# A change to a kernel

A Trainium2 kernel in raw Bass. Each change is traced through the code before it is run; then its result is given, and at the end why.

## The inputs

From the reference program:

~~~python
D_MODEL = 1024
BATCH = 1
SEQ = 1024
DEPTH = 1
DEC_BATCH = 8
DEC_SEQ = 1
PAST_LEN = 8192
PAGE_SIZE = 128
GLA_HEADS = 4
GLA_DK = 64
GLA_DV = 128
GLA_LOWRANK = 16
GLA_TAU = 16.0
GLA_CHUNK = 64
GLA_QK = GLA_HEADS * GLA_DK
GLA_V = GLA_HEADS * GLA_DV
ML_HEADS = 4
ML_D = 128
ML_CHUNK = 64
ML_W = ML_HEADS * ML_D
S5_GROUP = 16
S5_GROUPS = 32
S5_P = 64
S5_WIDTH = S5_GROUP * S5_GROUPS
MEM_LEN = 256
X_HEADS = 4
X_DH = D_MODEL // X_HEADS
D_FF = 2816
CONV_W = 3
EPS = 1e-6
NEG_BIG = -1e30
IN_SPLIT_SIZES = (GLA_QK, GLA_QK, GLA_V, GLA_V, GLA_LOWRANK,
                  ML_W, ML_W, ML_W, ML_W, ML_HEADS, ML_HEADS,
                  S5_WIDTH, D_MODEL, D_MODEL, D_MODEL)
W_IN_COLS = sum(IN_SPLIT_SIZES)
kernel_name = 'hybrid_gla_mlstm_s5_decoder_step'
~~~

The reference program's inputs, by name, type and shape:

~~~text
x_prompt: float32 [1, 1024, 1024]
x_sample: float32 [8, 1, 1024]
mem_prompt: float32 [1, 256, 1024]
cache_mem_k: float32 [1, 8, 256, 4, 256]
cache_mem_v: float32 [1, 8, 256, 4, 256]
state_gla: float32 [1, 8, 4, 64, 128]
state_mlstm_c: float32 [1, 8, 4, 128, 128]
state_mlstm_n: float32 [1, 8, 4, 128]
state_mlstm_m: float32 [1, 8, 4]
state_s5_re: float32 [1, 8, 32, 64]
state_s5_im: float32 [1, 8, 32, 64]
state_ffn_conv: float32 [1, 8, 2, 5632]
norm_mix: float32 [1, 1024]
w_in: float32 [1, 1024, 7192]
w_gla_alpha: float32 [1, 16, 256]
b_gla_alpha: float32 [1, 256]
gla_head_norm: float32 [1, 512]
b_mlstm_i: float32 [1, 4]
b_mlstm_f: float32 [1, 4]
mlstm_head_norm: float32 [1, 512]
s5_lam_re: float32 [1, 32, 64]
s5_lam_im: float32 [1, 32, 64]
s5_log_dt: float32 [1, 32]
s5_b_re: float32 [1, 32, 64, 16]
s5_b_im: float32 [1, 32, 64, 16]
s5_c_re: float32 [1, 32, 16, 64]
s5_c_im: float32 [1, 32, 16, 64]
s5_d: float32 [1, 512]
s5_w_glu: float32 [1, 512, 512]
w_branch_a: float32 [1, 512, 1024]
w_branch_b: float32 [1, 512, 1024]
w_branch_c: float32 [1, 512, 1024]
w_out: float32 [1, 1024, 1024]
norm_cross: float32 [1, 1024]
norm_mem: float32 [1, 1024]
w_cq: float32 [1, 1024, 1024]
w_ck: float32 [1, 1024, 1024]
w_cv: float32 [1, 1024, 1024]
w_co: float32 [1, 1024, 1024]
norm_ffn: float32 [1, 1024]
w_ffn_up: float32 [1, 1024, 5632]
ffn_conv_w: float32 [1, 3, 5632]
ffn_conv_b: float32 [1, 5632]
w_ffn_down: float32 [1, 2816, 1024]
norm_final: float32 [1024]
~~~

## The kernel

This version passes the check below. Parts that the changes do not touch are left out, as marked.

~~~python
import concourse.bass as bass
from concourse import mybir
from contextlib import ExitStack
import math
import numpy as np
F32 = mybir.dt.float32
F32R = mybir.dt.float32r
U8 = mybir.dt.uint8
ACT = mybir.ActivationFunctionType
ALU = mybir.AluOpType
AX = mybir.AxisListType
D = 1024
T = 1024
B = 8
N = T + B
TG, NTG = 344, 3
KT = D // 128
# ... lines 18 to 23 left out
LEVELS = 8
# ... lines 25 to 47 left out
O_XH = BASE
O_XL = O_XH + KT * N * 4
# ... lines 50 to 53 left out
O_TMP = O_WPL + N * 4
O_RB = O_TMP + 2 * N * 4
# ... lines 56 to 60 left out
ARENA = (229344 - O_ARENA) // 4
# ... lines 62 to 89 left out
def program(nc, I, O):
    ctx = ExitStack()
    with ctx:
# ... lines 93 to 98 left out
        XH = at("XH", [128, KT, N], O_XH, F32R)
        XL = at("XL", [128, KT, N], O_XL, F32R)
# ... lines 101 to 104 left out
        TMP = at("TMP", [128, 2, N], O_TMP)
        RB = at("RB", [128, N], O_RB)
# ... lines 107 to 114 left out
        CF = cst("CF", [128, 4, 128])
        IDENT, MASKNEG, ONES = (CF[:, k, :] for k in (0, 2, 3))
        LVL = cst("LVL", [128, LEVELS, 128], U8, 1)
        SC = cst("SC", [128, 64])
        GAIN = SC[:, 0:40].rearrange("p (a b) -> p a b", b=8)
        BALPHA, GLAN, MLN, S5D = SC[:, 40:42], SC[:, 42:46], SC[:, 46:50], SC[:, 50:54]
        SGN, EPSC, BIF, NSGN = SC[:, 54:55], SC[:, 55:56], SC[:, 56:57], SC[:, 57:58]
        WALPHA = cst("WALPHA", [16, 256])
        NRM = cst("NRM", [128, 16])
        UNIT, MASKR = cst("UNIT", [128, 128], F32R), cst("MASKR", [128, 128], F32R)
        PICK = cst("PICK", [128, 8], F32R)
        def area(name, shape, first, dt=F32):
            assert first + math.prod(shape[1:]) <= ARENA, (name, first + math.prod(shape[1:]), ARENA)
            return at(name, shape, O_ARENA + 4 * first, dt)
        def acc(slot):
            return ps[:, 3 * slot:3 * slot + 3, 0:TG]
        def t3(ap):
            return ap.rearrange("p (a b) -> p a b", b=TG)
        def two(k):
            return ps[:, k:k + 2, :].rearrange("p a (c i) -> p (a c) i", i=128)
        consts_in = sem("consts_in")
        w_loaded = [sem("w_loaded0"), sem("w_loaded1")]
        w_hi, w_lo = sem("w_hi"), sem("w_lo")
        acc_ready, acc_free = sem("acc_ready"), [sem("acc_free0"), sem("acc_free1")]
        sq_ready, norm_dve, norm_pe, norm_act = sem("sq_ready"), sem("norm_dve"), sem("norm_pe"), sem("norm_act")
        norm_tail, norm_rb = sem("norm_tail"), sem("norm_rb")
        xn_ready, xh_ready, xl_ready = sem("xn_ready"), sem("xh_ready"), sem("xl_ready")
        act_step, dve_step = sem("act_step"), sem("dve_step")
        block = ctx.enter_context(nc.Block())
        def evacuated(eng, groups):
            eng.wait_ge(acc_free[0], (groups + 1) // 2)
            eng.wait_ge(acc_free[1], groups // 2)
        def sp_weights(sp):
            def slab(j):
                if j >= 2:
                    sp.wait_ge(w_lo, j - 1)
                sp.dma_start(WRAW[:, j % 2], I["wslabs"][j]).then_inc(w_loaded[j % 2], 16)
            def toeplitz(q):
                sp.wait_ge(s5_zero, 2)
                sp.wait_ge(s5_act, s5_out("gk", q + 1))
                for t in range(8):
                    o_ = 16 * (7 - t)
                    sp.dma_start(TT[0:128 - o_, t, :], GK[o_:128, :]).then_inc(tt_in, 16)
            sp.dma_start(SC[:], I["sc"]).then_inc(sc_in, 16)
            first = FILL_SLAB[-1] + 5
            for j in range(first):
                if j - 4 in FILL_SLAB:
                    g = FILL_SLAB.index(j - 4)
# ... lines 163 to 168 stand in the diff
                            toeplitz(q)
            assert (N_SLABS - first) % 2 == 0 and first % 2 == 1
            with sp.Fori(0, (N_SLABS - first) // 2) as i:
                for s in range(2):
                    sp.wait_ge(w_lo, i * 2 + s + first - 1)
                    src = I["wslabs"][bass.ds(i * 2 + s + first, 1)].rearrange("a p k m -> (a p) k m")
                    sp.dma_start(WRAW[:, (s + 1) % 2], src).then_inc(w_loaded[(s + 1) % 2], 16)
        def act_hi(act, n, slot, loaded, done):
            act.wait_ge(w_loaded[slot], loaded)
            if done is not None:
                act.wait_ge(acc_ready, done)
            nc.scalar.activation(WH[:, slot], WRAW[:, slot], ACT.Copy).then_inc(w_hi, 1)
        def dve_lo(dve, n, slot):
            dve.wait_ge(w_hi, n + 1)
            nc.vector.tensor_tensor(WL[:, slot], WRAW[:, slot], WH[:, slot].bitcast(F32),
                                    ALU.subtract).then_inc(w_lo, 1)
        def split_step(pe, out, slot, xh, xl, w, k, nk):
            for t in range(len(out)):
                pe.matmul(out[t], WH[:, slot, w, :], xh(k, t), start=(k == 0), stop=False)
                pe.matmul(out[t], WH[:, slot, w, :], xl(k, t), start=False, stop=False)
            for t in range(len(out)):
                last = pe.matmul(out[t], WL[:, slot, w, :], xh(k, t), start=False, stop=(k == nk - 1))
            return last
        def split_product(pe, out, slot, xh, xl, k0, nk, step=1):
            for k in range(nk):
                last = split_step(pe, out, slot, xh, xl, k0 + k * step, k, nk)
            return last
        def xh_cols(k, t):
            return XH[:, k, t * TG:(t + 1) * TG]
        def xl_cols(k, t):
            return XL[:, k, t * TG:(t + 1) * TG]
        def banks(slot):
            return [ps[:, 3 * slot + t, 0:TG] for t in range(NTG)]
        fl_ready, fl_free, fl_stored = sem("fl_ready"), sem("fl_free"), sem("fl_stored")
        def staged(g):
            return (STAGE if g < 12 else STAGE2)[:, :]
        def filled(point):
            return sum(k for p, k in FILL[:FILL_AT[point] + 1])
        def fill_bank(g):
            return (g + 1) % 2 if g < 4 else 0
        def pe_fill(pe, point):
            done = filled(point)
            for f in range(done - FILL[FILL_AT[point]][1], done):
                g, k = divmod(f, KT)
                if k == 0:
                    pe.wait_ge(w_lo, FILL_SLAB[g] + 1)
                    if g < 2:
                        evacuated(pe, G_SU + 3 + g)
# ... lines 217 to 226 left out
                act.wait_ge(fl_ready, g + 1)
                if g:
                    act.wait_ge(fl_stored, 16 * g)
                nc.scalar.activation(t3(staged(g)), acc(fill_bank(g)), ACT.Copy, scale=FILL_SCALE[g]).then_inc(fl_free, 1)
                act_hi(act, n + 2, n % 2, 16 * (n // 2 + 2), None)
        def dve_fill(dve, point):
            for g in groups_in(point):
                dve_lo(dve, FILL_SLAB[g] + 2, FILL_SLAB[g] % 2)
        def pe_project(pe, n0, g0, count, xh=None, xl=None):
            xh, xl = xh or xh_cols, xl or xl_cols
            def one(n, free, slot, gslot):
                pe.wait_ge(w_lo, n + 1)
                pe.wait_ge(acc_free[gslot], free)
                split_product(pe, banks(gslot), slot, xh, xl, 0, KT).then_inc(acc_ready, 1)
            if count > 1:
                with pe.Fori(0, count // 2) as i:
                    for s in range(2):
                        one(i * 2 + (n0 + s), i + (g0 + s) // 2, (n0 + s) % 2, (g0 + s) % 2)
            if count % 2:
                one(n0 + count - 1, (g0 + count - 1) // 2, (n0 + count - 1) % 2, (g0 + count - 1) % 2)
        def act_project(act, n0, g0, count, dst, z0, scale=1.0):
            def one(n, g, slot, gslot, z, half):
                act.wait_ge(acc_ready, g + 1)
                nc.scalar.activation(t3(dst[:, bass.ts(z, N)]), acc(gslot), ACT.Copy,
                                     scale=scale).then_inc(acc_free[gslot], 1)
                act_hi(act, n + 2, slot, half, None)
            if count > 1:
                with act.Fori(0, count // 2) as i:
                    for s in range(2):
                        one(i * 2 + (n0 + s), i * 2 + (g0 + s), (n0 + s) % 2, (g0 + s) % 2,
                            i * 2 + (z0 + s), i * 16 + 16 * ((n0 + s) // 2 + 2))
            if count % 2:
                c = count - 1
                one(n0 + c, g0 + c, (n0 + c) % 2, (g0 + c) % 2, z0 + c, 16 * ((n0 + c) // 2 + 2))
        def dve_project(dve, n0, count):
            if count > 1:
                with dve.Fori(0, count // 2) as i:
                    for s in range(2):
                        dve_lo(dve, i * 2 + (n0 + s + 2), (n0 + s) % 2)
            if count % 2:
                dve_lo(dve, n0 + count + 1, (n0 + count - 1) % 2)
        def pe_start(pe, n0, g0, ks, xl):
            for s in range(2):
                n, g = n0 + s, g0 + s
                pe.wait_ge(w_lo, n + 1)
                pe.wait_ge(acc_free[g % 2], g // 2)
                for k in range(KT):
                    if s == 0:
                        pe.wait_ge(xl_ready, KT * ks + k + 1)
# ... lines 276 to 282 stand in the diff
                    pe.wait_ge(acc_free[(g0 + s) % 2], (g0 + s) // 2)
                if s == 0:
                    pe.wait_ge(xl_ready, KT * ks + k + 1)
                last = split_step(pe, banks((g0 + s) % 2), (n0 + s) % 2, xh_cols, xl_cols, k, k, KT)
                if k == KT - 1:
                    last.then_inc(acc_ready, 1)
        SS = GT
        def act_square(act, done, count, tile, slot, width):
            if done is not None:
                act.wait_ge(norm_dve, done)
            nc.scalar.activation(TMP[:, slot, 0:width], tile, ACT.Square).then_inc(sq_ready, 1)
        def dve_sum(dve, count, first, slot, width, before):
            dve.wait_ge(sq_ready, count + 1)
            if first:
                nc.vector.tensor_copy(SS[:, 0:width], TMP[:, slot, 0:width]).then_inc(norm_dve, 1)
            else:
                dve.wait_ge(norm_dve, before)
                nc.vector.tensor_tensor(SS[:, 0:width], SS[:, 0:width], TMP[:, slot, 0:width],
                                        ALU.add).then_inc(norm_dve, 1)
        def act_round(act, k, hi, width, tiles):
            for kt in tiles:
                act.wait_ge(xn_ready, KT * k + kt + 1)
                nc.scalar.activation(hi[:, kt, :], TMP[:, kt % 2, 0:width], ACT.Copy).then_inc(xh_ready, 1)
        def dve_norm_diag(dve, st, k, width):
            cols = 2 if width == MEM else 9
            dve.wait_ge(norm_act, 2 * k + 1)
            st.link(nc.vector.reciprocal(NRM[:, 0:cols], NRM[:, 0:cols]))
            if width == N:
                st.link(nc.vector.tensor_scalar(SS[:, T:N], IDENT[:, 120:128], NRM[:, 8:9], None, ALU.mult))
            c = min(width, T) // 128
            nc.vector.tensor_tensor(SS[:, 0:c * 128].rearrange("p (c i) -> p c i", i=128),
                                    IDENT.unsqueeze(1).to_broadcast([128, c, 128]),
                                    NRM[:, 0:c].unsqueeze(2).to_broadcast([128, c, 128]), ALU.mult).then_inc(norm_dve, 1)
            dve.wait_ge(norm_act, 2 * k + 2)
        def dve_rest(dve, k, kt, width, hi, lo):
            dve.wait_ge(xh_ready, KT * k + kt + 1)
            nc.vector.tensor_tensor(lo[:, kt, :], TMP[:, kt % 2, 0:width], hi[:, kt, :].bitcast(F32),
                                    ALU.subtract).then_inc(xl_ready, 1)
            dve.wait_ge(xl_ready, KT * k + kt + 1)
        MEMT = at("MEMT", [128, KT, MEM], O_XL + 2 * N * 4)
        MEMH = at("MEMH", [128, KT, MEM], O_XL + 6 * N * 4, F32R)
        MEML = at("MEML", [128, KT, MEM], O_XH + 6 * N * 4, F32R)
        LVLIN = at("LVLIN", [128, LEVELS, 128], O_XH + 2 * N * 4)
        sc_in, mem_half = sem("sc_in"), sem("mem_half")
        MEMK = area("MEMK", [128, KT, MEM], 0)
        MEMV = area("MEMV", [128, 2, D], 2048)
        XIN = area("XIN", [128, KT, N], ARENA - KT * N)
        mem_in, x_in, mem_kv_out = sem("mem_in"), sem("x_in"), sem("mem_kv_out")
        v_step = sem("v_step")
        def pool_load_first(pool):
# ... lines 333 to 343 stand in the diff
            act.dma_start(O["mem_v"], MEMV[:]).then_inc(mem_kv_out, 16)
        def act_load_first(act):
            act.dma_start(MEMT[:, 0:4], I["memT"][:, 0:4]).then_inc(mem_half, 16)
        def act_mem(act):
            def raised(k):
                nc.scalar.activation(MEMH[:, k, :], MEMT[:, k, :], ACT.Copy, scale=GAIN[:, 1, k:k + 1]).then_inc(xh_ready, 1)
# ... lines 350 to 357 stand in the diff
                    act.wait_ge(acc_ready, ready)
                if step is not None:
                    act.wait_ge(v_step, step)
                act_hi(act, None, n % 2, 16 * (n // 2 + 1), None)
            def values_out(f):
                for mt in range(2):
                    last = nc.scalar.activation(MEMV[:, mt, 512 * f:512 * f + 512], ps[:, 2 + 2 * f + mt, :], ACT.Copy,
                                                scale=NRM[:, 12 + mt:13 + mt])
                last.then_inc(acc_free[f], 1)
            act.wait_ge(sc_in, 16)
            act.wait_ge(mem_half, 16)
            raised(0)
            hi(0)
            for k in range(1, KT):
                if k == 4:
                    act.wait_ge(mem_in, 48)
                raised(k)
            hi(1)
            nc.scalar.activation(W(0), SPAR[:, 2, :], ACT.Exp).then_inc(s5_exp, 1)
            for k in range(4):
                square(k)
            hi(2, 1)
            for k in range(4, KT):
                square(k)
            hi(3, 2)
            act.wait_ge(s5_red, 1)
            nc.scalar.activation(W(1), W(4), ACT.Exp).then_inc(s5_exp, 1)
            nc.scalar.activation(W(2), W(5), ACT.Sin).then_inc(s5_exp, 1)
            nc.scalar.activation(W(3), W(5), ACT.Sin, scale=0.5).then_inc(s5_exp, 1)
            act.wait_ge(norm_pe, 1)
            nc.scalar.activation(NRM[:, 12:14], ps[:, 6, 0:2], ACT.Sqrt, bias=EPSC, scale=1.0 / D).then_inc(norm_act, 1)
# ... lines 389 to 414 stand in the diff
                nc.vector.scalar_tensor_tensor(out=MEML[:, k, :], in0=MEMT[:, k, :], scalar=GAIN[:, 1, k:k + 1],
                                               in1=MEMH[:, k, :].bitcast(F32), op0=ALU.mult, op1=ALU.subtract).then_inc(xl_ready, 1)
            def total(k):
                dve_sum(dve, k, k == 0, k % 2, MEM, k)
            def total_x(k):
                dve_sum(dve, KT + k, k == 0, k % 2, N, 9 + k)
            def keys_out(g):
                dve.wait_ge(acc_ready, g + 1)
                nc.vector.tensor_tensor(MEMK[:, g, :], ps[:, g % 6, 0:MEM], RB[:, 0:MEM], ALU.mult).then_inc(acc_free[g % 2], 1)
            def lo(n):
                dve_lo(dve, n, n % 2)
            def root_inverse(first, count):
                st.link(nc.vector.reciprocal(NRM[:, first:first + count], NRM[:, first:first + count]))
            def diagonals(first, count):
                return nc.vector.tensor_tensor(SS[:, 0:count * 128].rearrange("p (c i) -> p c i", i=128),
                                               IDENT.unsqueeze(1).to_broadcast([128, count, 128]),
                                               NRM[:, first:first + count].unsqueeze(2).to_broadcast([128, count, 128]),
                                               ALU.mult)
            dve.wait_ge(sc_in, 16)
            dve.wait_ge(mem_half, 16)
            rest(0)
            lo(0)
            for k in range(1, KT):
                if k == 4:
                    dve.wait_ge(mem_in, 48)
                rest(k)
            lo(1)
            for k in range(4):
                total(k)
            lo(2)
            for k in range(4, KT):
                total(k)
            lo(3)
            dve.wait_ge(norm_act, 1)
            root_inverse(12, 2)
            diagonals(12, 2).then_inc(norm_dve, 1)
            lo(4)
# ... lines 452 to 486 stand in the diff
                if g >= 6:
                    pe.wait_ge(acc_free[g % 2], (g - 6) // 2 + 1)
                for k in range(KT):
                    if g == 0:
                        pe.wait_ge(xl_ready, k + 1)
                    last = split_step(pe, [ps[:, g % 6, 0:MEM]], g % 2, lambda k, t: MEMH[:, k, :],
                                      lambda k, t: MEML[:, k, :], k, k, KT)
                last.then_inc(acc_ready, 1)
            def columns(bank, cols):
                for c, first in enumerate(cols):
                    last = pe.matmul(ps[:, bank, c:c + 1], SS[:, first:first + 128], ONES[:, 0:1], start=True, stop=True)
                last.then_inc(norm_pe, 1)
            for g in range(3):
                keys(g)
            pe.wait_ge(mem_in, 48)
            pe.wait_ge(norm_dve, 8)
            columns(6, (0, 128))
            keys(3)
            pe.wait_ge(norm_dve, 9)
            pe.matmul(ps[:, 7, 0:MEM], ONES, SS[:, 0:MEM], start=True, stop=True).then_inc(norm_pe, 1)
            for g in range(4, KT):
                keys(g)
            def wide(w, s, kk):
                return w[:, s, 4 * kk:4 * kk + 4, :].rearrange("p a m -> p (a m)")
            for f in range(2):
                pe.wait_ge(acc_free[0], 2 + f)
                pe.wait_ge(acc_free[1], 2 + f)
                for j in range(4 * f, 4 * f + 4):
                    pe.wait_ge(w_lo, SL_CV + j + 1)
                    s = j % 2
                    for kk in range(2):
                        k = 2 * (j % 4) + kk
                        for mt in range(2):
                            out = ps[:, 2 + 2 * f + mt, :]
                            c = slice(mt * 128, mt * 128 + 128)
                            pe.matmul(out, MEMH[:, k, c], wide(WH, s, kk), start=(k == 0), stop=False)
# ... lines 523 to 532 stand in the diff
                        for t in range(NTG):
                            last = pe.matmul(ps[:, t, 0:TG], ONES, SS[:, t * TG:(t + 1) * TG], start=True, stop=True)
                        last.then_inc(norm_pe, 1)
        SU = area("SU", [128, 4 * N], 0)
        SUT = SU[:, :].rearrange("p (q n) -> p q n", n=N)
        def act_mix_in(act):
            act_project(act, SL_SPECIAL, G_SPECIAL, 1, GT, 0)
            act.wait_ge(mem_kv_out, 32)
            act_project(act, SL_SU, G_SU, 4, SU, 0)
        def dve_mix_in(dve, st):
            dve_project(dve, SL_SPECIAL, 1)
            dve_project(dve, SL_SU, 4)
        def pe_mix_in(pe):
            pe_first(pe, SL_SPECIAL, G_SPECIAL, 1)
            pe_project(pe, SL_SU + 1, G_SU + 1, 3)
        pos = [4 * N]
        def nxt(name, shape):
            t = area(name, shape, pos[0])
            pos[0] += (math.prod(shape[1:]) + 7) // 8 * 8
            return t
        SPAR = nxt("SPAR", [128, 3, 32])
        USS = at("USS", [8, 8, 8, 16], O_ARENA + 4 * pos[0])
        SB, SCC = nxt("SB", [128, 2, 32, 16]), nxt("SCC", [128, 2, 32, 16])
        H0 = nxt("H0", [128, 2, 32, 8])
        BB, IBB = nxt("BB", [128, 32, 16]), nxt("IBB", [128, 32, 16])
        PW, PWD = nxt("PW", [128, 2, 32, 9]), nxt("PWD", [128, 2, 32, 8])
        WP = nxt("WP", [128, 15, 32])
        XP = nxt("XP", [128, 8, 8, 16])
        RC = (nxt("RC0", [128, 8, 128]), at("RC1", [128, 8, 128], O_RB))
        RS = (nxt("RS0", [128, 8, 128]), at("RS1", [128, 8, 128], O_ROWS))
        OT = (nxt("OT0", [128, 8, 9, 16]), nxt("OT1", [128, 8, 9, 16]))
        assert pos[0] - 1152 <= ARENA - KT * N
        USU, U = nxt("USU", [128, 8, 128]), nxt("U", [128, 8, 128])
        UG = USU[:, :, :].rearrange("p g (j c) -> p g j c", c=16)
        EP = USU
        BT1 = nxt("BT1", [128, 8, 128])
        TT, HST = nxt("TT", [128, 8, 128]), nxt("HST", [128, 8, 128])
        GK = nxt("GK", [128, 128])
        US, HN = nxt("US", [128, 8, 8]), nxt("HN", [128, 8, 8])
        SOUT, USS2 = nxt("SOUT", [128, 32, 9]), nxt("USS2", [8, 128])
        STAGE = nxt("STAGE", [128, N])
        W32 = at("W32", [128, 32, 32], O_ROWS)
        SCR = at("SCR", [128, 1024], O_WPL)
        T4 = at("T4", [128, 2, 8, 128], O_TMP)
        pool_step = sem("pool_step")
        s5_in, s5_exp, s5_red = sem("s5_in"), sem("s5_exp"), sem("s5_red")
        s5_tables = sem("s5_tables")
        s5_act = sem("s5_act")
        s5_out = counts("tok0", "tok", "decay", "gk", "u", "bt", "st", "su", "swap0", "swap", "y0", "y", "ys")
        s5_zero = sem("s5_zero")
# ... lines 583 to 587 left out
        W = lambda k: W32[:, k, :] if k < 17 else WP[:, k - 17, :]
        def pool_s5_prepare(pool, st):
            L = st.link
            tt = lambda o_, a, b_, op: L(nc.gpsimd.tensor_tensor(o_, a, b_, op))
            M, AD, SU_ = ALU.mult, ALU.add, ALU.subtract
# ... lines 593 to 605 left out
            nc.gpsimd.tensor_scalar(W(5), W(6), 3.1415925, -3.1415925, ALU.min, ALU.max).then_inc(s5_red, 1)
            pool.wait_ge(s5_red, 1)
# ... lines 608 to 628 left out
            nc.gpsimd.tensor_tensor(W(11), W(11), W(12), AD).then_inc(s5_red, 1)
            pool.wait_ge(s5_zero, 1)
# ... lines 631 to 638 left out
            pool.wait_ge(s5_in, 48)
            L(nc.gpsimd.tensor_scalar(SB[:, 1], SB[:, 1], NSGN, None, M))
            L(nc.gpsimd.tensor_scalar(SCC[:, 0], SCC[:, 0], SGN, None, M))
            L(nc.gpsimd.tensor_scalar(H0[:, 1], H0[:, 1], NSGN, None, M))
# ... lines 643 to 645 left out
            tt(BB[:, :, :], SB[:, 0], fr, M)
            tt(t5, SB[:, 1], fi, M)
            tt(BB[:, :, :], BB[:, :, :], t5, AD)
            tt(IBB[:, :, :], SB[:, 1], fr, M)
            tt(t5, SB[:, 0], fi, M)
# ... lines 651 to 665 left out
        def pool_s5_tables(pool, st, q):
            tt = lambda o_, a, b_, op: st.link(nc.gpsimd.tensor_tensor(o_, a, b_, op))
            M, AD, SU_ = ALU.mult, ALU.add, ALU.subtract
# ... lines 669 to 687 left out
            for half in range(2):
# ... lines 689 to 691 left out
                tt(ot[:, o4, :, :], SCC[:, 0, g4, :].unsqueeze(2).to_broadcast(sh9),
                   PW[:, 0, g4, :].unsqueeze(3).to_broadcast(sh9), M)
                tt(t9, SCC[:, 1, g4, :].unsqueeze(2).to_broadcast(sh9),
# ... lines 695 to 714 left out
        def act_s5(act):
            act_fill(act, "w")
            for q in range(4):
# ... lines 718 to 726 left out
                else:
                    act.wait_ge(s5_zero, 3)
# ... lines 729 to 771 left out
        def dve_s5(dve, st):
            L = st.link
            tt = lambda o_, a, b_, op: L(nc.vector.tensor_tensor(o_, a, b_, op))
            M, AD, SU_ = ALU.mult, ALU.add, ALU.subtract
            nc.vector.memset(TT[:, :, :], 0.0).then_inc(s5_zero, 1)
            nc.vector.memset(HST[:, :, 0:1], 0.0).then_inc(s5_zero, 1)
            dve.wait_ge(s5_zero, 3)
            dve_fill(dve, "w")
            for q in range(4):
# ... lines 781 to 795 left out
                nc.vector.tensor_tensor_scan(flat(EP[:, :, :]), flat(HST[:, :, :]), flat(T4[:, 0]), 0.0,
                                             ALU.mult, ALU.add).then_inc(s5_scan, 1)
# ... lines 798 to 810 left out
                h0, ih0 = H0[:, 0, gs, :], H0[:, 1, gs, :]
# ... lines 812 to 919 left out
        def act_glu(act):
            def hi(q):
                nc.scalar.activation(SUH[:, q, :], SUT[:, q, :], ACT.Copy).then_inc(glu_hi, 1)
            act.wait_ge(s5_done, 4)
            act.wait_ge(glu_in, 3)
            hi(0)
            act_fill(act, "s3g")
            hi(1)
            hi(2)
            nc.scalar.activation(SUT[:, 3, :], SUT[:, 3, :], ACT.Gelu_apprx_tanh).then_inc(glu_in, 1)
            act.wait_ge(glu_in, 4)
            hi(3)
            for m in range(4):
# ... lines 933 to 935 left out
                nc.scalar.activation(t3(TMP[:, m % 2, :]), acc((GR_GLU + m) % 2), ACT.Sigmoid).then_inc(glu_sig, 1)
# ... lines 937 to 945 left out
        def dve_glu(dve):
            dve.wait_ge(glu_in, 4)
            for m in range(4):
                dve.wait_ge(glu_sig, m + 1)
                dve.sem_inc(acc_free[(GR_GLU + m) % 2], 1)
                nc.vector.tensor_tensor(SUT[:, m, :], SUT[:, m, :], TMP[:, m % 2, :], ALU.mult).then_inc(glu_out, 1)
# ... lines 952 to 962 left out
        def act_headnorm_square(act, tiles):
            nc.scalar.activation(TMP[:, 0, 0:4 * B].rearrange("p (h b) -> p h b", b=B), tiles[:, :, T:N],
                                 ACT.Square).then_inc(hn_sq, 1)
        def act_headnorm_root(act, k):
            act.wait_ge(hn_sum, k + 1)
            nc.scalar.activation(RB[:, 0:4 * B], ps[:, 6, 0:4 * B], ACT.Sqrt, bias=EPSC, scale=1.0 / 128).then_inc(hn_rms, 1)
        def pe_headnorm(pe, k):
            pe.wait_ge(hn_sq, k + 1)
            pe.matmul(ps[:, 6, 0:4 * B], ONES, TMP[:, 0, 0:4 * B], start=True, stop=True).then_inc(hn_sum, 1)
        def dve_headnorm(dve, st, k, tiles, gain):
            dve.wait_ge(hn_rms, k + 1)
            st.link(nc.vector.reciprocal(RB[:, 0:4 * B], RB[:, 0:4 * B]))
            for h in range(4):
                o_ = tiles[:, h, T:N]
                nc.vector.scalar_tensor_tensor(out=o_, in0=o_, scalar=gain[:, h:h + 1], in1=RB[:, B * h:B * h + B],
                                               op0=ALU.mult, op1=ALU.mult).then_inc(hn_done, 1)
# ... lines 979 to 1039 left out
        def act_mlstm(act, st):
# ... lines 1041 to 1055 left out
            for h in range(4):
# ... lines 1057 to 1064 left out
                for c in range(NCH):
                    nc.scalar.activation(TMP[:, 0, chunk(c)], two(3)[:, c, :], ACT.Exp,
# ... lines 1067 to 1075 left out
                nc.scalar.activation(TMP[:, 0, 0:T].rearrange("p (c i) -> p c i", i=128), KE[:, :, :],
# ... lines 1077 to 1087 left out
        def dve_mlstm_rows(dve, st):
            L = st.link
            M, AD = ALU.mult, ALU.add
# ... lines 1091 to 1095 left out
        def dve_mlstm(dve, st):
            L = st.link
            tt = lambda o_, a, b_, op: L(nc.vector.tensor_tensor(o_, a, b_, op))
            M, AD, SU_ = ALU.mult, ALU.add, ALU.subtract
# ... lines 1100 to 1145 left out
            for h in range(4):
# ... lines 1147 to 1151 left out
                nc.vector.tensor_tensor(ST[:, :, :], c8(TMP[:, 0, 0:T]), two(5), M).then_inc(ml_dve, 1)
# ... lines 1153 to 1178 left out
                L(nc.vector.reciprocal(DEN[:, 0, :], DEN[:, 0, :]))
# ... lines 1180 to 1187 left out
                nc.vector.tensor_reduce(DEN[:, 1, :], c8(TMP[:, 0, 0:T]), AX.X, AD).then_inc(ml_dve, 1)
                dve.wait_ge(ml_rt, h + 1)
                L(nc.vector.reciprocal(DEN[:, 2, :], DEN[:, 2, :]))
# ... lines 1191 to 1200 left out
                L(nc.vector.reciprocal(RS8[:, :], RS8[:, :]))
# ... lines 1202 to 1275 left out
        def gated(m0_g, sl, base_m, func, tiles):
            def act_part(act, m):
# ... lines 1278 to 1281 left out
                nc.scalar.activation(t3(TMP[:, m % 2, :]), acc(g % 2), func).then_inc(ml_gate, 1)
                act_hi(act, n + 2, n % 2, 16 * (n // 2 + 2), None)
            def dve_part(dve, m):
                dve.wait_ge(ml_gate, base_m + m + 1)
                dve.sem_inc(acc_free[(m0_g + m) % 2], 1)
                nc.vector.tensor_tensor(tiles[:, m, :], tiles[:, m, :], TMP[:, m % 2, :], ALU.mult).then_inc(ml_y, 1)
# ... lines 1288 to 1350 left out
        def act_gla(act, st):
# ... lines 1352 to 1358 left out
            for hp in range(2):
# ... lines 1360 to 1369 left out
                for l in range(1, LEVELS):
                    act.wait_ge(gl_d, (LEVELS - 1) * hp + l)
                    q_, k_ = (QT[:, :], KTL[:, :]) if l % 2 else (TMP[:, 0, 0:T], TMP[:, 1, 0:T])
# ... lines 1373 to 1400 left out
        def dve_gla_decay(dve, st):
            L = st.link
            M, AD, SU_ = ALU.mult, ALU.add, ALU.subtract
# ... lines 1404 to 1419 left out
        def dve_gla(dve, st):
            L = st.link
            M, AD, SU_ = ALU.mult, ALU.add, ALU.subtract
# ... lines 1423 to 1441 left out
            for hp in range(2):
# ... lines 1443 to 1482 left out
                for l in range(LEVELS):
                    n = LEVELS * hp + l
                    if l + 1 < LEVELS:
                        if l + 1 >= 3:
                            dve.wait_ge(gl_p, n)
                        q_, k_ = (QT[:, :], KTL[:, :]) if (l + 1) % 2 else (TMP[:, 0, 0:T], TMP[:, 1, 0:T])
# ... lines 1489 to 1509 left out
                L(nc.vector.reciprocal(GMS[:, :], GMS[:, :]))
# ... lines 1511 to 1516 left out
        def pe_gla_decay(pe):
            pe.wait_ge(fl_free, 20)
            pe.wait_ge(ml_on, 4)
            pe.wait_ge(consts_in, 32)
            for hp in range(2):
                for t in range(NTG):
                    last = pe.matmul(banks(hp)[t], WALPHA[:, hp * 128:hp * 128 + 128], GT[0:16, t * TG:(t + 1) * TG],
# ... lines 1524 to 1528 left out
        def pe_gla(pe):
            pe.wait_ge(acc_free[1], (G_MO + 4) // 2)
            pe.wait_ge(gl_in, 48)
            for hp in range(2):
# ... lines 1533 to 1569 left out
                for l in range(LEVELS):
                    if l == 0:
                        q_, k_ = GQT[:, hp, 0:T], GKT[:, hp, 0:T]
                    else:
                        pe.wait_ge(gl_qk, 2 * ((LEVELS - 1) * hp + l))
                        q_, k_ = (QT[:, :], KTL[:, :]) if l % 2 else (TMP[:, 0, 0:T], TMP[:, 1, 0:T])
# ... lines 1576 to 1651 left out
        def act_gates(act):
# ... lines 1653 to 1655 left out
            for b in range(3):
                for p in range(4):
                    n, g = SL_GATE + 4 * b + p, G_GATE + 8 * b + 2 * p
                    for s in range(2):
# ... lines 1660 to 1663 left out
                        nc.scalar.activation(TMP[:, s, :], ZS[:, s, :], ACT.Sigmoid).then_inc(z_sig, 1)
# ... lines 1665 to 1667 left out
                    if b == 1 and p in (0, 1):
                        act.wait_ge(acc_ready, G_GATE + 8)
                        if p == 0:
                            act.dma_start(XR[:, 0:4, :], I["xT"][:, 0:4, :]).then_inc(x_again, 16)
# ... lines 1672 to 1674 left out
                    if b == 2:
                        if p == 3:
                            act.wait_ge(x_again, 16)
                            act.dma_start(XR[:, 4:8, :], I["xT"][:, 4:8, :]).then_inc(x_again, 16)
                        for m in range(2 * p, 2 * p + 2):
                            act.wait_ge(gate_slots, 16 + m + 1)
                            nc.scalar.activation(XH[:, m, :], MG[:, m, :], ACT.Copy).then_inc(xh_ready, 1)
        def dve_gates(dve):
            dve.wait_ge(gl_out, 64)
            for b in range(3):
                for p in range(4):
                    n, g = SL_GATE + 4 * b + p, G_GATE + 8 * b + 2 * p
                    for s in range(2):
                        j, slot, tmp, mg = 8 * b + 2 * p + s, (g + s) % 2, TMP[:, s, :], MG[:, 2 * p + s, :]
                        dve.wait_ge(acc_ready, g + s + 1)
                        dve.wait_ge(z_sig, j + 1)
                        nc.vector.tensor_tensor(t3(tmp if b else mg), t3(tmp), acc(slot), ALU.mult).then_inc(acc_free[slot], 1)
# ... lines 1692 to 1701 left out
                    if b == 2:
                        for m in range(2 * p, 2 * p + 2):
                            dve.wait_ge(xh_ready, KT * 2 + m + 1)
                            nc.vector.tensor_tensor(XL[:, m, :], MG[:, m, :], XH[:, m, :].bitcast(F32),
                                                    ALU.subtract).then_inc(xl_ready, 1)
        def act_split(act, ks, src, kts):
            for kt in kts:
                nc.scalar.activation(XH[:, kt, :], src[:, kt, :], ACT.Copy).then_inc(xh_ready, 1)
        def dve_split(dve, ks, src, lo):
            for kt in range(KT):
                dve.wait_ge(xh_ready, KT * ks + kt + 1)
                nc.vector.tensor_tensor(lo[:, kt, :], src[:, kt, :], XH[:, kt, :].bitcast(F32),
# ... lines 1714 to 1726 left out
        def act_next(act, n0, g0, k, ks, gain):
            for m in range(KT):
                g = g0 + m
                act.wait_ge(acc_free[g % 2], g // 2 + 1)
                nc.scalar.activation(next_hi(m), XR[:, m, :], ACT.Copy,
                                     scale=GAIN[:, gain, m:m + 1]).then_inc(xh_ready, 1)
                act_hi(act, None, (n0 + m) % 2, 16 * ((n0 + m) // 2 + 2), None)
                act_square(act, 9 * k + m - 1, None, XR[:, m, :], m % 2, N)
        def dve_next(dve, st, n0, g0, k, ks, gain, rest=None):
            st.link(nc.vector.memset(SS[:, :], 0.0))
            for m in range(KT):
# ... lines 1738 to 1745 left out
                nc.vector.scalar_tensor_tensor(out=next_lo(m), in0=x, scalar=GAIN[:, gain, m:m + 1],
                                               in1=next_hi(m).bitcast(F32), op0=ALU.mult,
# ... lines 1748 to 1750 left out
        def pe_entry(pe, n0, g0, k, ks):
            for s in range(2):
# ... lines 1753 to 1755 left out
                for kt in range(KT):
                    if s == 0:
                        pe.wait_ge(xl_ready, KT * ks + kt + 1)
                    last = split_step(pe, banks(g % 2), (n0 + s) % 2, next_hi_cols, next_lo_cols, kt, kt, KT)
                    if s == 0 and kt == 6:
# ... lines 1761 to 1765 left out
                    if s == 1 and kt == 2:
# ... lines 1767 to 1770 left out
                    if s == 1 and kt == 5:
                        pe.wait_ge(norm_act, 2 * k + 2)
                        pe.matmul(ps[:, 6, 0:B], ONES, SS[:, T:N], start=True, stop=True).then_inc(norm_tail, 1)
                last.then_inc(acc_ready, 1)
        def act_entry(act, k):
            act.wait_ge(norm_pe, 2 * k + 1)
            nc.scalar.activation(NRM[:, 0:9], ps[:, 6, 0:9], ACT.Sqrt, bias=EPSC, scale=1.0 / D).then_inc(norm_act, 1)
            act.wait_ge(norm_pe, 2 * k + 2)
            nc.scalar.activation(RB[:, 0:T].rearrange("p (a b) -> p a b", b=512), ps[:, 6:8, :],
                                 ACT.Copy).then_inc(norm_act, 1)
            act.wait_ge(norm_tail, k - 1)
            nc.scalar.activation(RB[:, T:N], ps[:, 6, 0:B], ACT.Copy).then_inc(norm_rb, 1)
# ... lines 1783 to 1832 left out
        def pe_cross(pe):
# ... lines 1834 to 1883 left out
            for t in range(8):
# ... lines 1885 to 1893 left out
                elif t == MID:
# ... lines 1895 to 1978 left out
        def dve_cross(dve, st):
# ... lines 1980 to 1984 left out
            with dve.Fori(0, KT // 2) as i:
                for s in range(2):
                    g = G_CQ + s
                    dve.wait_ge(acc_ready, i * 2 + (g + 1))
                    nc.vector.scalar_tensor_tensor(out=t3(QXF[:, bass.ts(i * 2 + s, N)]), in0=acc(g % 2),
                                                   scalar=256.0 ** -0.5, in1=t3(RB[:, :]), op0=ALU.mult,
                                                   op1=ALU.mult).then_inc(acc_free[g % 2], 1)
# ... lines 1992 to 1997 left out
            for t in range(8):
                if t == MID + 2:
                    dve.wait_ge(y_s, 1)
                    L(nc.vector.tensor_reduce(SM32[:, 2:3], ps[:, 7, 0:256], AX.X, ALU.max))
                    nc.vector.tensor_scalar(SM32[:, 0:1], SM32[:, 2:3], -1.0, None, ALU.mult).then_inc(y_max, 1)
                    dve.wait_ge(y_exp, 1)
                    L(nc.vector.reciprocal(SM32[:, 3:4], SM32[:, 1:2]))
                    nc.vector.tensor_scalar(S32[:, :], S32[:, :], SM32[:, 3:4], None, ALU.mult).then_inc(y_p, 1)
# ... lines 2006 to 2009 left out
                nc.vector.tensor_scalar(SMX[:, :, t % 2], SMX[:, :, 4 + t % 2], -1.0, None, ALU.mult).then_inc(x_max, 1)
                dve.wait_ge(x_exp, 4 * t + 4)
                L(nc.vector.reciprocal(SMX[:, :, 6 + t % 2], SMX[:, :, 2 + t % 2]))
                nc.vector.tensor_tensor(PA[t % 2][:, :, :], PA[t % 2][:, :, :],
                                        SMX[:, :, 6 + t % 2:7 + t % 2].to_broadcast([128, 4, MEM]), ALU.mult).then_inc(x_pn, 1)
# ... lines 2015 to 2103 left out
        def pe_end_spread(pe, t):
            pe.wait_ge(norm_act, 8 + 3 * t + 2)
            pe.matmul(ps[:, 7, 0:TG], ONES, SS[:, third(t)], start=True, stop=True).then_inc(norm_pe, 1)
        def act_end_root(act, t):
            act.wait_ge(norm_pe, 8 + 2 * t + 1)
            nc.scalar.activation(NRM[:, 0:3], ps[:, 6, 0:3], ACT.Sqrt, bias=EPSC, scale=1.0 / D).then_inc(norm_act, 1)
        def act_end_diag(act, t):
# ... lines 2111 to 2114 left out
            last.then_inc(norm_act, 1)
        def act_end_rows(act, t):
            act.wait_ge(norm_pe, 8 + 2 * t + 2)
            nc.scalar.activation(RB[:, third(t)], ps[:, 7, 0:TG], ACT.Copy).then_inc(norm_act, 1)
        def act_ffn(act, st):
            act_entry(act, 3)
            def silu(i, tile, k, per_t):
                act.wait_ge(f_conv, i * (per_t // 2) + ((tile + k) // 2 + 1))
                nc.scalar.activation(TMP[:, 0, :], CA[:, 1, :], ACT.Silu).then_inc(f_silu, 1)
            def product_hi(i, tile, k, buf, per_t):
                act.wait_ge(f_mul, i * (per_t // 2) + ((tile + k) // 2 + 1))
                nc.scalar.activation(HH[:, buf, k // 2, :], TMP[:, 1, :], ACT.Copy).then_inc(f_hi, 1)
# ... lines 2127 to 2163 left out
        def dve_ffn(dve, st):
            L = st.link
            M, AD = ALU.mult, ALU.add
# ... lines 2167 to 2193 left out
            def product(i, tile, k, per_t):
                dve.wait_ge(f_silu, i * (per_t // 2) + ((tile + k) // 2 + 1))
                nc.vector.tensor_tensor(TMP[:, 1, :], CA[:, 0, :], TMP[:, 0, :], M).then_inc(f_mul, 1)
            def product_lo(i, tile, k, buf, per_t):
                p = (tile + k) // 2 + 1
                dve.wait_ge(f_hi, i * (per_t // 2) + p)
                nc.vector.tensor_tensor(HL[:, buf, k // 2, :], TMP[:, 1, :], HH[:, buf, k // 2, :].bitcast(F32),
                                        ALU.subtract).then_inc(f_lo, 1)
                dve.wait_ge(f_lo, i * (per_t // 2) + p)
            def up(i, n, g, tile, c2, buf, per_n, per_g, per_t, whole):
                for k in range(4):
                    dve.wait_ge(acc_ready, i * per_g + (g + k + 1))
                    dve.wait_ge(u_slots, i * per_t + (tile + k + 1))
                    nc.vector.tensor_tensor(t3(UB[:, k % 2, 2:N + 2]), acc((g + k) % 2), t3(RB[:, :]),
# ... lines 2208 to 2217 left out
            def down(i, n, g, tile, c2, buf, per_n, per_g, per_t):
                for m in range(8):
# ... lines 2220 to 2225 left out
                    elif m == 1:
                        conv_one_back(i, c2, 3, per_t)
                    elif m == 2:
                        conv_two_back(i, c2, 3, per_t)
                    elif m == 3:
                        dve_lo(dve, i * per_n + (n + 2), n % 2)
                    elif m == 4:
                        product(i, tile, 3, per_t)
                    elif m == 5:
# ... lines 2235 to 2251 left out
            def scale(t, m):
                if m == 0:
                    dve.wait_ge(norm_act, 8 + 3 * t + 3)
                x = XR[:, m, third(t)]
                nc.vector.scalar_tensor_tensor(out=x, in0=x, scalar=GAIN[:, 4, m:m + 1], in1=RB[:, third(t)],
                                               op0=M, op1=M).then_inc(xn_ready, 1)
# ... lines 2258 to 2265 left out
            def root_inverse(t):
                dve.wait_ge(norm_act, 8 + 3 * t + 1)
                nc.vector.reciprocal(NRM[:, 0:3], NRM[:, 0:3]).then_inc(norm_tail, 1)
# ... lines 2269 to 2292 left out
        def sp_final(sp):
            for t in range(NTG):
                for k in range(0, KT, 2):
                    sp.wait_ge(xn_ready, KT * 2 + KT * t + k + 2)
                    sp.dma_start(O["y"][:, k:k + 2, third(t)], XR[:, k:k + 2, third(t)]).then_inc(y_stored, 16)
            sp.wait_ge(y_stored, 16 * 4 * NTG)
        @block.sync
        def _(sp):
            sp_weights(sp)
            sp_final(sp)
# ... lines 2303 to 2371 left out
def lay_out(x):
# ... lines 2373 to 2378 left out
    a["xT"] = feat(toks)
# ... lines 2380 to 2419 left out
    lvl = z((128, LEVELS, 128), np.float32)
    lvl[:, 0] = np.eye(128, dtype=np.float32)
    for l in range(1, LEVELS):
        h = 1 << (l - 1)
        same = (r[:, None] // (2 * h)) == (r[None, :] // (2 * h))
        lvl[:, l] = same & ((r[:, None] // h) % 2 == 0) & ((r[None, :] // h) % 2 == 1)
    a["lvl"] = lvl
# ... lines 2427 to 2440 left out
    a["walpha"] = f["w_gla_alpha"][0]
# ... lines 2442 to 2449 left out
    a["s5b"] = parts(f["s5_b_re"][0], f["s5_b_im"][0])
    a["s5c"] = parts(f["s5_c_re"][0].transpose(0, 2, 1), f["s5_c_im"][0].transpose(0, 2, 1))
    a["s5h0"] = parts(f["state_s5_re"][0].transpose(1, 2, 0), f["state_s5_im"][0].transpose(1, 2, 0))
# ... lines 2453 to 2469 left out
    I = {k: nc.dram_tensor(f"in_{k}", v.shape, mybir.dt.from_np(v.dtype), kind="ExternalInput").ap()
         for k, v in arrays.items()}
    O = {k: nc.dram_tensor(f"out_{k}", s, F32, kind="ExternalOutput").ap() for k, s in _OUT.items()}
    for k in ("yb", "yc"):
        I[k] = nc.dram_tensor(f"scratch_{k}", (128, 4, N), F32, kind="Internal").ap()
# ... lines 2475 to 2502 left out
    I, O = tensors(nc, arrays)
# ... lines 2504 to 2506 left out
~~~

## The check

Each version is built for the chip and then run in the instruction-level simulator with its race detector on. The run must end, and the outputs must be finite and agree with the reference within bounds. A version can fail by a data race, a semaphore race, a deadlock, NaN or inf, wrong values, a read of memory that it has not written, or a refusal by the build. The simulator fills memory that was never written with NaN and refuses most reads of bytes that still belong to an earlier tile. The race detector takes semaphore waits and drains, with what follows from them, as order. Queue order serves between TensorE's matmuls and transposes, except in the row-tile case below; on another engine it does not order a compute instruction's write after an earlier compute instruction's read, whatever the distance. It also counts as data races, when nothing orders them, two engines on one PSUM bank and 32-partition quadrant, reads included; two matmuls from different row tiles of one tiling mode into one bank and quadrant; and two Pool instructions in which different Q7 cores both read or both write the same 16 partitions, the cores being counted from each operand's start partition. A wait on an engine's compute instruction covers its earlier compute instructions. Most reads of SBUF or PSUM bytes last written under another tensor's name are refused, padding included.

## Change 1, to the kernel above

~~~diff
--- before.py
+++ after.py
@@ -163,6 +163,7 @@
                     sp.wait_ge(fl_free, g + 1)
                     sp.dma_start(I["spill"][g], staged(g)).then_inc(fl_stored, 16)
                 slab(j)
+                sp_behind_slab(sp, j)
                 if j - 4 in FILL_SLAB:
                     for q in range(4):
                         if FILL_SLAB.index(j - 4) + 1 == filled(f"s{q}a") // KT:
@@ -276,7 +277,8 @@
                     last = split_step(pe, banks(g % 2), n % 2, xh_cols, xl, k, k, KT)
                 last.then_inc(acc_ready, 1)
         def pe_first(pe, n0, g0, ks):
-            order = [(s, k) for s in range(2) for k in range(2)] + [(s, k) for k in range(2, KT) for s in range(2)]
+            order = [(0, 0), (0, 1), (0, 2), (1, 0), (1, 1), (0, 3), (1, 2), (0, 4),
+                     (1, 3), (0, 5), (1, 4), (0, 6), (1, 5), (0, 7), (1, 6), (1, 7)]
             for s, k in order:
                 if k == 0:
                     pe.wait_ge(w_lo, n0 + s + 1)
@@ -333,11 +335,20 @@
             pool.dma_start(MEMT[:, 4:8], I["memT"][:, 4:8]).then_inc(mem_in, 16)
             pool.dma_start(CF[:], I["cf"]).then_inc(mem_in, 16)
             pool.dma_start(SPAR[:], I["s5par"]).then_inc(mem_in, 16)
-            pool.dma_start(XIN[:], I["xT"]).then_inc(x_in, 16)
-            for dst, name in ((SB, "s5b"), (SCC, "s5c"), (H0, "s5h0")):
-                pool.dma_start(dst[:], I[name]).then_inc(s5_in, 16)
-            for dst, name in ((LVLIN, "lvl"), (WALPHA, "walpha")):
-                pool.dma_start(dst[:], I[name]).then_inc(consts_in, 16)
+        def sp_behind_slab(sp, j):
+            for k in {2: (0,), 3: (1,), 4: (2,), 5: (3,), 6: (4, 5), 7: (6, 7)}.get(j, ()):
+                if k:
+                    sp.wait_ge(x_in, 16 * k)
+                sp.dma_start(XIN[:, k, :], I["xT"][:, k, :]).then_inc(x_in, 16)
+            if j == 8:
+                sp.dma_start(SB[:], I["s5b"]).then_inc(s5_in, 16)
+            elif j == 9:
+                sp.dma_start(SCC[:], I["s5c"]).then_inc(s5_in, 16)
+            elif j == 10:
+                sp.dma_start(H0[:], I["s5h0"]).then_inc(s5_in, 16)
+                sp.dma_start(WALPHA[:], I["walpha"]).then_inc(consts_in, 16)
+            elif j == 11:
+                sp.dma_start(LVLIN[:], I["lvl"]).then_inc(consts_in, 16)
         def act_store_mem(act):
             evacuated(act, 10)
             act.dma_start(O["mem_k"], MEMK[:]).then_inc(mem_kv_out, 16)
@@ -350,8 +361,7 @@
             def square(k):
                 act_square(act, k - 1 if k >= 2 else None, k, MEMT[:, k, :], k % 2, MEM)
             def square_x(k):
-                if k == 0:
-                    act.wait_ge(x_in, 16)
+                act.wait_ge(x_in, 16 * k + 16)
                 act_square(act, 8 + k if k >= 2 else None, KT + k, XIN[:, k, :], k % 2, N)
             def hi(n, ready=None, step=None):
                 if ready is not None:
@@ -389,26 +399,29 @@
             hi(4, 3)
             act.wait_ge(norm_pe, 2)
             nc.scalar.activation(RB[:, 0:MEM], ps[:, 7, 0:MEM], ACT.Copy).then_inc(norm_act, 1)
+            square_x(0)
             for n in range(5, 10):
                 hi(n, n - 1)
-                square_x(n - 5)
-            for n in range(10, 13):
+                square_x(n - 4)
+            for n in range(10, 12):
                 hi(n, None, n - 9)
-                square_x(n - 5)
+                square_x(n - 4)
+            hi(12, None, 3)
             hi(13, 9)
             values_out(0)
-            hi(14, None, 4)
             act.wait_ge(norm_pe, 3)
             nc.scalar.activation(NRM[:, 0:9], ps[:, 6, 0:9], ACT.Sqrt, bias=EPSC, scale=1.0 / D).then_inc(norm_act, 1)
-            hi(15, None, 5)
+            hi(14, None, 4)
             act.wait_ge(norm_pe, 4)
             nc.scalar.activation(t3(RB[:, :]), acc(0), ACT.Copy).then_inc(norm_act, 1)
+            act_round(act, 1, XH, N, range(0, 1))
+            hi(15, None, 5)
+            act_round(act, 1, XH, N, range(1, 2))
             hi(16, None, 6)
-            act_round(act, 1, XH, N, range(0, 1))
+            act_round(act, 1, XH, N, range(2, 3))
             hi(17, 10)
-            act_round(act, 1, XH, N, range(1, 2))
             values_out(1)
-            act_round(act, 1, XH, N, range(2, KT))
+            act_round(act, 1, XH, N, range(3, KT))
         def dve_mem(dve, st):
             def rest(k):
                 dve.wait_ge(xh_ready, k + 1)
@@ -452,35 +465,46 @@
             dve.wait_ge(norm_act, 2)
             for g in range(4):
                 keys_out(g)
+            total_x(0)
             for n in range(5, 9):
                 lo(n)
-                total_x(n - 5)
+                total_x(n - 4)
                 keys_out(n - 1)
-            for n in range(9, 13):
+            for n in range(9, 12):
                 lo(n)
-                total_x(n - 5)
+                total_x(n - 4)
+            lo(12)
             lo(13)
-            lo(14)
             dve.sem_inc(xn_ready, KT)
             dve.wait_ge(norm_act, 3)
             root_inverse(0, 9)
             st.link(nc.vector.tensor_scalar(SS[:, T:N], IDENT[:, 120:128], NRM[:, 8:9], None, ALU.mult))
             diagonals(0, 8).then_inc(norm_dve, 1)
+            dve.wait_ge(s5_red, 2)
+            nc.vector.reciprocal(W(14), W(11)).then_inc(s5_zero, 1)
+            lo(14)
+            def normed(kt):
+                nc.vector.scalar_tensor_tensor(out=TMP[:, kt % 2, :], in0=XIN[:, kt, :], scalar=GAIN[:, 0, kt:kt + 1],
+                                               in1=RB[:, :], op0=ALU.mult, op1=ALU.mult).then_inc(xn_ready, 1)
+            def rest_x(kt):
+                dve_rest(dve, 1, kt, N, XH, XL)
+            dve.wait_ge(norm_act, 4)
+            normed(0)
+            normed(1)
+            rest_x(0)
             lo(15)
+            normed(2)
+            lo(16)
+            rest_x(1)
+            normed(3)
+            rest_x(2)
+            lo(17)
+            for kt in range(4, KT):
+                normed(kt)
+                rest_x(kt - 1)
+            rest_x(KT - 1)
             dve.wait_ge(consts_in, 32)
             st.link(nc.vector.tensor_copy(LVL[:], LVLIN[:]))
-            dve.wait_ge(s5_red, 2)
-            nc.vector.reciprocal(W(14), W(11)).then_inc(s5_zero, 1)
-            lo(16)
-            dve.wait_ge(norm_act, 4)
-            for kt in range(KT + 1):
-                if kt < KT:
-                    nc.vector.scalar_tensor_tensor(out=TMP[:, kt % 2, :], in0=XIN[:, kt, :], scalar=GAIN[:, 0, kt:kt + 1],
-                                                   in1=RB[:, :], op0=ALU.mult, op1=ALU.mult).then_inc(xn_ready, 1)
-                if kt >= 1:
-                    dve_rest(dve, 1, kt - 1, N, XH, XL)
-                if kt == 1:
-                    lo(17)
         def pe_mem(pe):
             def keys(g):
                 pe.wait_ge(w_lo, g + 1)
@@ -523,10 +547,10 @@
                             pe.matmul(out, MEMH[:, k, c], wide(WL, s, kk), start=False, stop=False)
                             last = pe.matmul(out, MEML[:, k, c], wide(WH, s, kk), start=False, stop=(k == KT - 1))
                     last.then_inc(acc_ready if j % 4 == 3 else v_step, 1)
-                    if j == 4:
+                    if j == 3:
                         pe.wait_ge(norm_dve, 17)
                         columns(6, [128 * c for c in range(8)] + [N - 128])
-                    if j == 5:
+                    if j == 4:
                         pe.wait_ge(norm_dve, 18)
                         pe.wait_ge(acc_free[0], 5)
                         pe.wait_ge(acc_free[1], 4)
~~~

### Trace

1. The hunks, in order.
   - `sp_weights`: `sp_behind_slab(sp, j)` follows each `slab(j)`.
   - `pe_first`: a new order of the 16 (s, k) pairs.
   - Pool loads: XIN, SB, SCC, H0, LVLIN and WALPHA move to SP, with XIN in eight pieces. This touches x_in, s5_in and consts_in.
   - `square_x`: waits for `16 * k + 16`.
   - `act_mem`: `square_x(0)` comes earlier, and the hi and round calls are reordered. This touches TMP, XH, NRM and RB.
   - `dve_mem`: totals, los, normed and rests are reordered, and the `LVL` copy moves to the end.
   - `pe_mem`: the columns move from j == 4 to j == 3, and the ones product from j == 5 to j == 4.

2. XIN loads. Slab 2 issues piece 0, slab 3 waits x_in 16 and issues piece 1, and slab 7 issues pieces 6 and 7, waiting for 96 and then 112. Only one increment of x_in is in flight at a time, so `square_x(0)` at 16, `square_x(4)` at 80 and `square_x(7)` at 128 each name one piece. SP also needs w_lo 1 for slab 2 and w_lo 6 for slab 7, and neither depends on a later XIN piece: lo(5) precedes total_x(1), and lo(6) needs total_x(1), which uses piece 1. This closes.

3. s5_in and consts_in. SB, SCC and H0 bring s5_in to 48, and the Pool wait is `s5_in, 48`, the full total. WALPHA and LVLIN bring consts_in to 32, and DVE and `pe_gla_decay` wait for 32. Overlapping increments do not matter when the wait is the full total.

4. `pe_first` order. Each s visits k = 0..7 ascending and once each. The s = 0 visits hold the xl_ready waits, and each (1, k) follows (0, k). The (0, 7) and (1, 7) visits give acc_ready in group order. This closes.

5. Square and total. Does `square_x(0)` overwrite TMP slot 0 too early? ACT has just waited `norm_pe, 2`, which PE gives after `norm_dve, 9`, past total(7), so both slots are free. `square_x(2)` waits norm_dve 10, which total_x(0) gives. `square_x(7)` waits 15, given by total_x(5). The totals end at norm_dve 17, which is PE's wait for the columns. total_x(0) overwrites SS after sq_ready 9, which follows norm_pe 2, so PE has read SS.

6. Is there a deadlock in the new norm order? PE at j = 3 finishes with acc_ready 9, then waits norm_dve 17; total_x(7) needs square_x(7), issued after `hi(11, None, 2)`, and v_step 2 comes from j = 1. ACT then does hi(12, None, 3), hi(13, 9) and values_out(0), and waits norm_pe 3, given at j = 3. DVE takes norm_act 3 and gives norm_dve 18. PE's j = 4 needs lo(12), already issued, and after it waits norm_dve 18 and acc_free 5 and 4, where values_out(0) supplies the fifth. Then norm_pe 4 releases RB and norm_act 4. hi(14, None, 4) takes v_step 4 from j = 4, before PE's next wait. No cycle appears.

7. Rounding and rests. ACT round 0 needs normed(0). DVE does normed(0), normed(1), rest_x(0), lo(15), normed(2), lo(16), rest_x(1), normed(3), rest_x(2), lo(17). ACT does round 0, hi(15), round 1, hi(16), round 2, hi(17), values_out(1), rounds 3..7. Each DVE wait meets an ACT item whose own input is earlier on DVE. hi(16) needs v_step 6, from j = 6 on slab 14, and lo(14) is earlier. For TMP, normed(2) reuses slot 0 after rest_x(0), which waits xh_ready 9 and xl_ready 9; normed(4) follows rest_x(2). This closes.

8. Do the earlier rounds hit MEMH, MEML or MEMT? MEML starts at tile 6 of XH and MEMH at tile 6 of XL. Rounds 6 and 7 follow hi(17, 10), and acc_ready 10 is the last values product. rest_x(6) waits on round 6. MEMT lies in XL tiles 2 and 3, last read by ACT squares that round 2 follows. None collides.

9. LVLIN is unchanged at `O_XH + 2 * N * 4`. With N = 1032, XH tile 2 starts at byte 8256 of XH and is 4128 bytes long; LVLIN is 8 * 128 * 4 = 4096 bytes from the same start. LVLIN is therefore inside XH[:, 2, :]. Formerly DVE waited `consts_in, 32` and copied LVLIN before its first normalised tile, so round 2, which waits for xn_ready, came after both the load and its read.

10. What orders them now? SP issues the LVLIN load after slab 11, which needs w_lo 10. ACT writes XH[:, 2, :] in `act_round(act, 1, XH, N, range(2, 3))` once xn_ready reaches 8 + 3 = 11, the count that `dve.sem_inc(xn_ready, KT)` and normed(0..2) make. The printed DVE path before normed(2) waits on norm_act 3 and 4, s5_red, xh_ready and the hi counts, but not on consts_in. The DVE wait on consts_in stands after `rest_x(KT - 1)`.

11. Could later slab loads carry the order? ACT waits w_loaded for slabs 12 to 16, issued on SP after LVLIN. The Trainium skill's DMA page says completion is not FIFO per issuing engine and that a dependent access must wait on the earlier transfer's own semaphore. x_in and s5_in cover other transfers. PE's printed consts_in wait is in `pe_gla_decay`, far later. No printed wait on the LVLIN load's own semaphore stands between the load's write and ACT's write to 4096 bytes per partition.

12. The consequence downstream: DVE's moved `nc.vector.tensor_copy(LVL[:], LVLIN[:])` follows rest_x(2), so round 2 has already run. With the load landing early, the copy reads bytes last written as XH. The copy comes after both writes.

13. The reciprocal `W(14)` still waits s5_red 2 and still precedes Pool's `s5_zero, 1` need; no new operand type appears there.

14. Forecast. The moved XIN, norm and rounding work appears ordered. The fault is LVLIN sharing XH tile 2 while its copy moved behind the rounding. The first conflict met is the unordered pair of writes, the SP load and ACT's round 2, independent of timing; the refused stale read by DVE comes later and is the close alternative. A data race is expected.

Verdict before the run: it fails with a data race (chance of passing: 3 in 100).

### Result

The version read memory that it had not written, or went out of bounds.

~~~text
RuntimeError: Attempt to read data for sbuf tensor LVLIN_71 (id: 28) accessed memory that's potentially conflicting with
  - XH_49 (line 96, 
~~~

## Trying a fix

Steps 9, 10 and 12 found this: the refused read of `LVLIN_71` against `XH_49` is the late `LVL` copy meeting round 2's bytes. The message is cut after "line 96". Both the `consts_in` wait and the copy must precede `normed(2)`, whose increment releases round 2.

~~~diff
--- before.py
+++ after.py
@@ -494,4 +494,6 @@
             rest_x(0)
             lo(15)
+            dve.wait_ge(consts_in, 32)
+            st.link(nc.vector.tensor_copy(LVL[:], LVLIN[:]))
             normed(2)
             lo(16)
@@ -504,6 +506,4 @@
                 rest_x(kt - 1)
             rest_x(KT - 1)
-            dve.wait_ge(consts_in, 32)
-            st.link(nc.vector.tensor_copy(LVL[:], LVLIN[:]))
         def pe_mem(pe):
             def keys(g):
~~~

Round 2 waits for `xn_ready` 11, which `normed(2)` completes, so both the load and the copy's read now come before its write to `XH[:, 2, :]`. The new wait should not deadlock: SP issues LVLIN behind slab 11, which needs only `w_lo` 10, and `lo(15)` is already past. The remaining risk is a fault elsewhere in the reordering, such as left-out Pool waits on the reused RB or XIN bytes. A pass is likely. Chance of passing: 87 in 100.

The patched version passed the check.

The run confirms the cure: the load and the copy's read now precede the increment that releases round 2; the patched version was not run on a chip. It gives up part of the deferral of the copy: `normed(2)` now waits for both constant loads, while `normed(0)` and `normed(1)` still come before the copy. In the forecast, "needs only `w_lo` 10" is too narrow: SP must first pass its earlier waits too, `x_in` 112 behind slab 7 among them. "Left-out Pool waits" was a guess about lines that are not printed.

## Why change 1 failed

The check's rule decides: most reads of bytes last written under another tensor's name are refused, and this copy's read is one. The original waited for `consts_in, 32` and copied before its normalising loop. A chip would be harmed: an early load gives `LVL` activations instead of masks.

The trace in hindsight. Steps 9 to 12 found the cause; step 14 ranked it wrongly. It says "The first conflict met is the unordered pair of writes", "independent of timing", and leaves the refused read as "the close alternative". That the detector would report the pair before the simulator refused the read was assumed, not checked.

Step 12 already had the means to weigh this: the copy follows round 2 on every schedule, by the printed `dve.wait_ge(xh_ready, KT * k + kt + 1)`. SP issues the load behind slab 11, while ACT reaches round 2 only after `hi(16, None, 6)`, so a load landing early, followed by a refused read, was the likely run.

In the failing version the write pair is ordered by ACT's waits for slabs 12 to 16, which SP issues after LVLIN on the same queue and over the same 128 partitions: by the DMA page each engine's increment lands after its earlier writes, so no race between the writers remains as a second fault. In the patched version its `consts_in` wait, which precedes `normed(2)`, orders the pair as well.

To carry over. When a copy out of a staging tensor is moved later, compute which bytes it shares with other tensors and check that their next write is still ordered after the copy. If the copy now always follows that write, weigh the refused read beside the race between the writers.
